# A change to a kernel

A Trainium2 kernel in raw Bass. Each change is traced through the code before it is run; then its result is given, and at the end why.

## The inputs

From the reference program:

~~~python
D_MODEL = 1024
BATCH = 1
SEQ = 256
DEPTH = 1
HEAD_DIM = 64
MIX_WIDTH = D_MODEL
FOX_WIDTH = MIX_WIDTH // 2
SB_WIDTH = MIX_WIDTH - FOX_WIDTH
N_FOX_HEADS = FOX_WIDTH // HEAD_DIM
N_SB_HEADS = SB_WIDTH // HEAD_DIM
IN_PROJ_WIDTH = 3 * FOX_WIDTH + 3 * SB_WIDTH + N_FOX_HEADS
Q_BLOCK = 128
N_MEM = 256
N_XATTN_HEADS = 4
XATTN_HEAD_DIM = D_MODEL // N_XATTN_HEADS
N_GROUPS = 4
EXPERTS_PER_GROUP = 4
N_EXPERTS = N_GROUPS * EXPERTS_PER_GROUP
TOP_K_IN_GROUP = 2
D_FF_EXPERT = D_MODEL // 4
EPS = 1e-6
DEPTH_2 = 2
GRID_W = 64
CTX_LEN = 256
F_GROUPS = 4
F_GROUP_DIM = D_MODEL // 16
F_WIDTH = F_GROUPS * F_GROUP_DIM
M_HEADS = 4
M_HEAD_DIM = 3 * D_MODEL // 32
M_WIDTH = M_HEADS * M_HEAD_DIM
M_CHUNK = 64
K_CONV = 5
A_HEADS = 4
A_NOPE = 64
A_ROPE = 32
A_V = 3 * D_MODEL // 32
A_WIDTH = A_HEADS * A_V
Q_LORA = D_MODEL // 4
KV_LORA = D_MODEL // 8
ROPE_THETA = 10000.0
MLP_HIDDEN = 4 * D_MODEL
MIX_WIDTH_2 = F_WIDTH + M_WIDTH + A_WIDTH
_drawn_inputs = setup_inputs
def setup_inputs(seed=0):
    out = dict(first_inputs(seed))
    for name, value in second_inputs(seed + 1).items():
        if name != "x":
            out[name + "_2"] = value
    return out
def setup_inputs(seed=0):
    import zlib
    import numpy as np
    out = dict(_drawn_inputs(seed))
    spreads = {}
    factors = {'norm_fox_out': 2.827,
     'norm_sb_out': 2.868,
     'norm_xattn': 8.0,
     'norm_mem': 8.0,
     'norm_ffn': 3.016,
     'b_router_group': 64.0,
     'b_router_expert': 6.702,
     'norm_final': 2.692,
     'g_norm1_2': 8.0,
     'g_norm2_2': 4.611,
     'g_mlstm_2': 27.814,
     'g_q_norm_2': 8.0,
     'g_kv_norm_2': 8.0}
    for name, (base, spread) in spreads.items():
        noise = np.random.default_rng([zlib.crc32(name.encode()), seed]).standard_normal(out[name].shape)
        drawn = base * np.exp(spread * noise) if base else spread * noise
        out[name] = __import__('jax').numpy.asarray(drawn.astype(out[name].dtype))
    for name, factor in factors.items():
        out[name] = (out[name] * factor).astype(out[name].dtype)
    return out
~~~

## The kernel

This version passes the check below. Parts that the changes do not touch are left out, as marked.

~~~python
from contextlib import ExitStack
import numpy as np
import concourse.bass as bass
from concourse import mybir
F32 = mybir.dt.float32
F32R = mybir.dt.float32r
ALU = mybir.AluOpType
ACT = mybir.ActivationFunctionType
AX_X = mybir.AxisListType.X
P = 128
D = 1024
KT = D // P
# ... lines 13 to 19 left out
MH = 4
MD = 96
# ... lines 22 to 29 left out
CTX, LAT, ALL = slice(0, T), slice(T, 2 * T), slice(0, 2 * T)
# ... lines 31 to 54 left out
COL = {}
_at = 0
for _name, _n in _COLS:
    COL[_name] = (_at, _n)
    _at += _n
N_COLS = _at
# ... lines 61 to 70 left out
NORM, SQ_AT, ADD_AT, STEPS, HALVES = {}, {}, {}, {}, {}
_sq = _add = 0
for _i, (_name, _steps, _halves) in enumerate(NORM_LIST):
    NORM[_name], STEPS[_name], HALVES[_name] = _i, _steps, _halves
# ... lines 75 to 107 left out
class Jobs:
    def __init__(self):
        self.first, self.engines, self.counted = {}, [], []
    def add(self, phase, count, engine, counted=True):
# ... lines 112 to 118 left out
    def emptied(self, n):
        engine = self.engines[n]
        if engine.startswith("mlstm"):
            return "ml_sum", MH * (int(engine[-1]) + 1)
        return f"job_emptied_{engine}", self.engines[: n + 1].count(engine)
# ... lines 124 to 137 left out
def build(nc, w_stream, table_in, small_in, x_in, mem_in, ctx_in, out):
    with ExitStack() as stack:
        sems = {}
        def S(name):
            if name not in sems:
                sems[name] = stack.enter_context(nc.semaphore(name))
            return sems[name]
        base = (nc.sbuf_base + 31) // 32 * 32
        top = [0]
        def at(name, shape, off, dtype=F32):
            n = int(np.prod(shape[1:]))
            return nc.alloc_sbuf_tensor_at(name, list(shape), dtype, offset=base + 4 * off)
        def take(n):
            top[0] += n
            return top[0] - n
        table = at("table", [P, N_COLS], take((N_COLS + 7) // 8 * 8))
# ... lines 154 to 159 left out
        sq_at = take(5 * 512)
        sq = at("sq", [P, 5, 512], sq_at)
        rows_at = take(5 * 512)
# ... lines 163 to 167 left out
        rstd = at("rstd", [P, 2 * T], take(2 * T))
        small = at("small", [P, 256], take(256))
        modv = at("modv", [P, 192], take(192))
        gmod = at("gmod", [P, 2 * NL, 16], take(64))
        cparts = at("cparts", [P, 100], take(104), F32R)
        gcol = at("gcol", [P, 2, 4, MH], take(32))
# ... lines 174 to 180 stand in the diff
        heads = at("heads", [P, KT, T], w0 + 6144)
        kx = at("kx", [P, KT, T], w0 + 8192)
        vx = at("vx", [P, TB, D], w0 + 10240)
        sbt = [at(f"sbt{i}", [P, 4, 512], w0 + 12288 + i * 2048) for i in range(2)]
        qx = at("qx", [P, KT, T], w0)
        gates = at("gates", [P, NE, T], w0)
        eg = at("eg", [P, 512], w0 + 4096)
        hidh = at("hidh", [P, 2, T], w0 + 4608, F32R)
        hidl = at("hidl", [P, 2, T], w0 + 5120, F32R)
        qkp = at("qkp", [MD, 8, TB, 260], w0)
        qa = at("qa", [MD, MH, 512], w0)
# ... lines 192 to 207 stand in the diff
        prob = [sq[:, i, :] for i in range(2)]
        probT = [sq[:, 2 + i, :] for i in range(2)]
        fa = sq[:, 0:2, :].rearrange("p a (b c) -> p a b c", b=TB)
        rows = [rows_buf[32 * d:32 * d + MH] for d in range(2)]
        bank = [stack.enter_context(nc.psum_tensor(f"bank{i}", [P, 512], F32)) for i in range(8)]
        def tab(name, rows=P):
            a, n = COL[name]
            return table[0:rows, a:a + n]
# ... lines 216 to 218 left out
        ident, ones = tab("ident"), tab("ones")
        row_ident = [ident[32 * d:32 * d + MH, 32 * d:32 * d + MH] for d in range(2)]
        m_ge = tab("m_ge").rearrange("p (k t) -> p k t", k=2)
# ... lines 222 to 224 left out
            def link(self, ins):
                ins.then_inc(self.sem, 1)
                self.n += 1
                self.eng.wait_ge(self.sem, self.n if self.more is None else self.more + self.n)
# ... lines 229 to 237 left out
        def emptied(ins, engine):
            ins.then_inc(S(f"job_emptied_{engine}"), 1)
        def wait_emptied(eng, phase, j):
            sem, count = JOBS.emptied(JOBS.number(phase, j))
# ... lines 242 to 244 left out
        def mlb(l, i):
            return JOBS.number(f"mlstm_{l}", i) % 4
        def ml_args(l, h, kb, d):
            if l == 0:
                return 2 * (4 * h + kb) + d + 1
# ... lines 250 to 255 stand in the diff
            sp.dma_start(table[:, 0:N_EARLY], table_in[:, 0:N_EARLY]).then_inc(S("early_in"), 16)
            sp.dma_start(res[:, :, LAT], x_in).then_inc(S("x_in"), 16)
            for s in range(RING):
                sp.dma_start(ring[:, s, :], w_stream[s]).then_inc(S(f"piece_in{s}"), 16)
            sp.dma_start(table[:, N_EARLY:], table_in[:, N_EARLY:]).then_inc(S("table_in"), 16)
            sp.dma_start(res[:, :, CTX], mem_in).then_inc(S("mem_in"), 16)
# ... lines 262 to 266 left out
            sp.wait_ge(S("norm_out"), normed("fin2")[1])
# ... lines 268 to 270 left out
        def _(pool):
            pool.wait_ge(S("u_v"), normed("mem")[1])
            pool.dma_start(res[:, :, CTX], ctx_in).then_inc(S("ctx_in"), 16)
# ... lines 274 to 277 left out
        def _(act):
            ch = Chain(act, "act_step")
            hi_at = [0]
            def hi_part(s, landed, used):
# ... lines 282 to 284 left out
                act.activation(wh[:, s, :], ring[:, s, :], ACT.Copy).then_inc(S("w_hi"), 1)
# ... lines 286 to 294 left out
            def square(name, t, src, p, n, after=True):
                if name.startswith("head"):
                    dst = sq[0:p, 4, 0:n]
                elif t == 0 and name not in LOOPED:
                    dst = sq[0:p, 3, 0:n]
                else:
                    dst = sq[0:p, t % 2, 0:n]
                    if t >= 3:
                        act.wait_ge(S("norm_add"), ADD_AT[name] + t - 2)
                if len(src.shape) == 3:
                    dst = dst.rearrange("p (a t) -> p a t", a=src.shape[1])
                act.activation(dst, src, ACT.Square).then_inc(S("norm_sq"), 1)
            def root(name, p, n, width):
                i = NORM[name]
                act.wait_ge(S("norm_ms"), i + 1)
                if i:
                    sem, count = normed(NORM_LIST[i - 1][0])
                    act.wait_ge(S(sem), count)
                ch.link(act.activation(rstd[0:p, 0:n], bank[7][0:p, 0:n], ACT.Ln, bias=tab("eps")[0:p],
                                       scale=1.0 / width))
                act.activation(rstd[0:p, 0:n], rstd[0:p, 0:n], ACT.Exp, scale=-0.5).then_inc(S("norm_rstd"), 1)
# ... lines 316 to 319 left out
            def round_u(name, i, parts, ready=None):
                sem, count = ready or ("u_v", value_count(name, i))
# ... lines 322 to 344 left out
            def transposed(i):
# ... lines 346 to 348 left out
                act.activation(probT[i % 2], bank[6][:, :], ACT.Copy).then_inc(S("sm_pt"), 1)
            def log1p_rows(src, dst, sem_in, count, sem_out):
# ... lines 351 to 353 left out
                act.activation(dst, dst, ACT.Ln, bias=1.0).then_inc(S(sem_out), 1)
            act.preload_act_table_set("natural_log_exp_and_others")
            act.wait_ge(S("early_in"), 16)
            act.activation(small[:, 64:80], tab("c"), ACT.Exp, scale=-1.0).then_inc(S("c_exp"), 1)
# ... lines 358 to 390 left out
            for h in range(NF + 1):
                if h < NF:
# ... lines 393 to 398 left out
                    act.activation(t[:, 0, :], t[:, 0, :], ACT.Ln, bias=1.0).then_inc(S("sb_ln"), 1)
                if h >= 1:
                    g = h - 1
                    act.wait_ge(S("sb_arg"), g + 1)
                    act.activation(sbt[g % 2][:, 3, :], sbt[g % 2][:, 2, :], ACT.Exp).then_inc(S("sb_w"), 1)
# ... lines 404 to 439 left out
            act.activation(logit_rows[0:20, :], bank[6][0:20, 0:T], ACT.Identity,
                           bias=tab("b_route", 20)).then_inc(S("rt_rows"), 1)
# ... lines 442 to 446 left out
            act.activation(rt[:, :, 22:23], rt[:, :, 23:24], ACT.Exp).then_inc(S("rt_exp"), 1)
            for e in range(NE // 2):
                act.wait_ge(S("gate_full"), e + 1)
                act.activation(gates[:, 2 * e:2 * e + 2, :], bank[4 + e % 2][:, :].rearrange("p (a t) -> p a t", a=2),
                               ACT.Copy).then_inc(S("gate_in"), 1)
            split(S_MOE + 2)
            with act.Fori(0, NE // 2) as i:
                done = AHEAD
                for e, (gate_end, up_end) in enumerate(((1, 3), (11, 13))):
# ... lines 456 to 461 left out
                    act.activation(hidh[:, :, :].rearrange("p a t -> p (a t)"), eg[:, :],
                                   ACT.Copy).then_inc(S("moe_hi"), 1)
# ... lines 464 to 482 left out
            for l in range(NL):
# ... lines 484 to 486 left out
                if l == 0:
                    act.wait_ge(S("ctx_in"), 16)
                    act.wait_ge(S("norm_out"), normed("fin1")[1])
                    for k in range(KT):
                        square("n1_0", k, res[:, k, :], P, 512)
                root(f"n1_{l}", P, 2 * T, D)
                round_mod(l, 0)
                for d in range(2):
                    log1p_rows(rows[d][:, 1, :], rows[d][:, 2, :], "ml_f", 2 * l + d + 1, "ml_ln")
                for j in range(8):
                    split(p0 + j + AHEAD)
                    b = full(act, f"mqk_{l}", j)
                    if j < 4 and l:
                        last = act.activation(qkp[:, j, 1, 2:258], b[0:MD, 0:T], ACT.Copy)
                    else:
                        last = act.activation(qkp[:, j, :, 2:258],
                                              b[0:MD, :].rearrange("p (s t) -> p s t", s=2), ACT.Copy)
                    emptied(last, "act")
# ... lines 505 to 511 stand in the diff
                    emptied(act.activation(mo[:, j, cols], b[0:MD, 0:n], ACT.Sigmoid), "act")
                for j in range(8):
                    cc = cols if j < 4 else ALL
                    act.wait_ge(S("conv_sum"), 8 * l + j + 1)
                    act.activation(qc[:, j, cc], qc[:, j, cc], ACT.Silu).then_inc(S("conv_done"), 1)
                act.preload_act_table_set("natural_log_exp_and_others")
                for j in range(2):
                    split(p0 + 16 + j + AHEAD)
                    b = full(act, f"cq_{l}", j)
                    emptied(act.activation(cq[:, j, cols], b[:, 0:n], ACT.Copy), "act")
                split(p0 + 18 + AHEAD)
                b = full(act, f"ckv_{l}", 0)
                emptied(act.activation(ckv[:, :], b[:, :], ACT.Copy), "act")
                split(p0 + 19 + AHEAD)
                b = full(act, f"ckv_{l}", 1)
                emptied(act.activation(kr[:, :], b[0:MD, :], ACT.Copy), "act")
# ... lines 528 to 537 left out
                for d in range(2):
                    act.wait_ge(S("gcol_full"), 2 * l + d + 1)
                    act.activation(gcol[:, d, :, :], bank[4 + d][:, 0:16].rearrange("p (a b) -> p a b", a=4),
                                   ACT.Copy).then_inc(S("gcol_in"), 1)
# ... lines 542 to 550 left out
                for j in range(4):
                    b = full(act, f"va_{l}", j)
                    emptied(act.activation(va[:, j, :], b[:, 0:384], ACT.Copy), "act")
                for s in range(n // T):
                    sc = slice(cols.start + s * T, cols.start + (s + 1) * T)
                    for ft in range(2):
                        b = full(act, f"fa{s}_{l}", ft)
                        emptied(act.activation(fa[:, ft, :, :], b[:, :].rearrange("p (a t) -> p a t", a=2),
                                               ACT.Copy), "act")
                    for ft in range(2):
                        b = full(act, f"fy{s}_{l}", ft)
                        emptied(act.activation(yf[:, ft, sc], b[:, 0:T], ACT.Copy), "act")
                units = range(UNIT0["mctx0"], UNIT0["mlat1"]) if l == 0 else range(UNIT0["mlat1"], len(UNITS))
                for i in range(units.start, units.stop + 1):
                    if i < units.stop:
                        softmax(i)
                    if i > units.start:
                        transposed(i - 1)
# ... lines 569 to 626 stand in the diff
                    wait_emptied(act, f"out_{l}", m)
                    square(f"n2_{l}", m, res[:, m, cols], P, n)
                root(f"n2_{l}", P, n, D)
                round_mod(l, 1)
                for half, name in enumerate("ab"):
                    pu = p0 + N_IN2 + N_OUT2 + half * 32
                    b0, f0 = JOBS.number(f"up{name}_{l}"), JOBS.full(JOBS.number(f"up{name}_{l}"))
                    h0 = (2 * l + half) * MC
                    split(pu + AHEAD - 1)
                    with act.Fori(0, MC // 4) as i:
                        for j in range(4):
                            split_turn(i, 4, pu, j + AHEAD, j + AHEAD)
                            act.wait_ge(S("job_full"), i * 4 + (f0 + j))
                            r = sq[:, j % 2, 0:n]
                            v = sq[:, 2 + j % 2, 0:n]
# ... lines 642 to 654 left out
                    else:
# ... lines 656 to 658 left out
                        def down_squares(i, fixed=None):
                            for j in range(2):
# ... lines 661 to 666 left out
                                act.activation(sq[:, j, 0:n], src, ACT.Square).then_inc(S("norm_sq"), 1)
# ... lines 668 to 677 left out
        def _(pe):
            begun = []
            def mm(*operands, **flags):
                ins = pe.matmul(*operands, **flags)
                if begun:
                    begun.clear()
                    ins.then_inc(S("piece_used"), 1)
                return ins
            def claim(phase, j=0):
                n = JOBS.number(phase, j)
                if n >= 4:
                    sem, count = JOBS.emptied(n - 4)
# ... lines 690 to 731 left out
            def token_major(phase, j, n, c0):
                b = claim(phase, j)
                for p in range(2):
                    parts(n + p)
                    for tb in range(TB):
                        for k in range(4):
                            t = slice(c0 + tb * P, c0 + (tb + 1) * P)
                            last = prod_t(b[:, tb * T:(tb + 1) * T], n + p, k * T, T, uh[:, 4 * p + k, t],
                                          ul[:, 4 * p + k, t], p + tb + k == 0, p == 1 and k == 3,
                                          skip_group_check=True)
# ... lines 742 to 834 left out
            for h in range(NF + 2):
# ... lines 836 to 857 left out
                if h == 2:
                    pe.wait_ge(S("sm_out"), NF)
                    norm("fox", P, T)
                    pe.wait_ge(S("norm_rstd"), NORM["fox"] + 1)
# ... lines 862 to 950 left out
            for l in range(NL):
# ... lines 952 to 962 left out
                few_rows(p0 - 1, bank[4], ALL, f"n1_{l}").then_inc(S("ml_g_full"), 1)
# ... lines 964 to 991 left out
                pe.wait_ge(S("norm_rstd"), NORM[f"cq_{l}"] + 1)
                norm(norm_ckv, P, 512)
                pe.wait_ge(S("norm_out"), normed(f"cq_{l}")[1])
# ... lines 995 to 1008 left out
                pe.wait_ge(S("norm_out"), normed(f"ckv_{l}")[1])
# ... lines 1010 to 1018 left out
                for s in range(n // T):
# ... lines 1020 to 1027 left out
                    for ft in range(2):
                        b = claim(f"fy{s}_{l}", ft)
                        wait_emptied(pe, f"fa{s}_{l}", ft)
                        for nb in range(TB):
                            mm(b[:, 0:T], fa[:, ft, nb, 0:P], cn[:, nb, :], start=(nb == 0), stop=False)
                            last = mm(b[:, 0:T], fa[:, ft, nb, P:2 * P], sn[:, nb, :], start=False, stop=(nb == 1))
# ... lines 1034 to 1037 left out
                for i in range(units.start, units.stop + 2):
                    if i < units.stop:
                        scores(i)
                    if units.start < i <= units.stop:
                        transposes(i - 1)
                    if i >= units.start + 2:
# ... lines 1044 to 1095 stand in the diff
                s = p0 + N_IN2
                for m in range(KT):
                    b = claim(f"out_{l}", m)
                    for k, (xh, xl, nr) in enumerate(srcs):
# ... lines 1100 to 1108 left out
                for half, name in enumerate("ab"):
                    pu = p0 + N_IN2 + N_OUT2 + half * 32
                    b0 = JOBS.number(f"up{name}_{l}")
# ... lines 1112 to 1139 left out
        def _(dve):
            ch = Chain(dve, "dve_step")
            tt, ts, stt = dve.tensor_tensor, dve.tensor_scalar, dve.scalar_tensor_tensor
            lo_at = [0]
            def lo_part(s, count):
                dve.wait_ge(S("w_hi"), count)
                tt(wl[:, s, :], ring[:, s, :], wh[:, s, :].bitcast(F32), ALU.subtract).then_inc(S("w_lo"), 1)
# ... lines 1147 to 1153 left out
            def add_square(name, t, p, n):
# ... lines 1155 to 1158 left out
                tt(sq[0:p, 3, 0:n], sq[0:p, 3, 0:n], sq[0:p, t % 2, 0:n], ALU.add).then_inc(S("norm_add"), 1)
# ... lines 1160 to 1170 left out
            def norm(name, steps):
                dve.wait_ge(S("norm_rstd"), NORM[name] + 1)
                done = []
                for i, (parts, lows) in enumerate(steps):
                    for o, src, g, r in parts:
                        last = stt(o, src, g, r, ALU.mult, ALU.mult)
                    last.then_inc(S("u_v"), 1)
# ... lines 1178 to 1230 left out
            tt(cp[:, :, 2:4], silu_c, cp[:, :, 0:2].bitcast(F32), ALU.subtract).then_inc(S("c_parts"), 1)
# ... lines 1232 to 1241 left out
            ts(crow[:, 0, :], bank[6][0:NF, 0:T], tab("b_forget", NF), None, ALU.add).then_inc(S("fox_f"), 1)
# ... lines 1243 to 1247 left out
            ts(crow[:, 4, :], crow[:, 3, :], -1.0, None, ALU.mult).then_inc(S("fox_c"), 1)
# ... lines 1249 to 1256 left out
            for h in range(NF + 2):
                if h < NF:
                    t = sbt[h % 2]
                    dve.wait_ge(S("sb_ln"), h + 1)
                    stt(t[:, 1, :], bank[4 + h % 2][:, :], 0.0, t[:, 0, :], ALU.max,
                        ALU.add).then_inc(S("sb_softplus"), 1)
                    dve.wait_ge(S("sb_softplus"), h + 1)
                    logs = t[:, 1, :].rearrange("p (k t) -> p k t", k=2)
                    stt(logs, m_ge[:, :, 0:T], 0.0, logs, ALU.is_ge, ALU.mult).then_inc(S("sb_log"), 1)
                if 1 <= h <= NF:
                    g = h - 1
                    dve.wait_ge(S("sb_t"), g + 1)
                    tt(sbt[g % 2][:, 2, :].rearrange("p (k t) -> p k t", k=2),
                       bank[6][:, :].rearrange("p (k t) -> p k t", k=2), m_ge[:, :, 0:T],
                       ALU.add).then_inc(S("sb_arg"), 1)
# ... lines 1272 to 1278 left out
                if h == 4:
                    dve.wait_ge(S("norm_rstd"), NORM["fox"] + 1)
                    g = tab("g_fox")
                    for j in range(4):
                        stt(uv[:, j, LAT], heads[:, j, :], g[:, j:j + 1], rstd[:, 0:T], ALU.mult,
                            ALU.mult).then_inc(S("u_v"), 1)
# ... lines 1285 to 1333 left out
            ts(nbest, best, -1.0, None, ALU.mult).then_inc(S("rt_max"), 1)
# ... lines 1335 to 1345 left out
            tt(diff, m2, m1, ALU.subtract).then_inc(S("rt_diff"), 1)
# ... lines 1347 to 1357 left out
            ts(hidl[:, 0, 0:P], ones, 0.0, None, ALU.mult).then_inc(S("moe_lo"), 1)
# ... lines 1359 to 1361 left out
            with dve.Fori(0, NE // 2) as i:
# ... lines 1363 to 1374 left out
                for e, (gate_end, up_end) in enumerate(((1, 3), (11, 13))):
# ... lines 1376 to 1383 left out
                    tt(eg[:, :], bank[5][:, :], eg[:, :], ALU.mult).then_inc(S("moe_v"), 1)
# ... lines 1385 to 1411 left out
            dve.wait_ge(S("norm_rstd"), NORM["fin1"] + 1)
# ... lines 1413 to 1415 left out
            last.then_inc(S("norm_out"), 1)
            def norm_mod(l, k2):
# ... lines 1418 to 1431 left out
                norm(f"n{k2 + 1}_{l}", steps)
            for l in range(NL):
# ... lines 1434 to 1439 left out
                bg = tab(f"b_g_{l}")
                for d in range(2):
                    dve.wait_ge(S("ml_g_full"), l + 1)
                    ri, rf = slice(32 * d, 32 * d + MH), slice(64 + 32 * d, 64 + 32 * d + MH)
                    ts(rows[d][:, 0, :], bank[4][ri, :], bg[ri, :], None, ALU.add)
# ... lines 1445 to 1450 stand in the diff
                    dve.wait_ge(S("ml_ln"), 2 * l + d + 1)
                    ch.link(stt(rr[:, 1, :], rr[:, 1, :], 0.0, rr[:, 2, :], ALU.min, ALU.subtract))
                    if d == 0:
                        runs = [(slice(0, 512), False)]
# ... lines 1455 to 1462 left out
                    scan(2, 1, ALU.add)
                    ch.link(tt(rr[:, 0, :], rr[:, 0, :], rr[:, 2, :], ALU.subtract))
                    scan(3, 0, ALU.max)
                    ch.link(tt(rr[:, 4, :], rr[:, 2, :], rr[:, 3, :], ALU.add))
                    ts(rr[:, 3, :], rr[:, 3, :], -1.0, None, ALU.mult).then_inc(S("ml_rows"), 1)
# ... lines 1468 to 1490 left out
                dve.wait_ge(S("norm_rstd"), NORM[f"cq_{l}"] + 1)
                for j in range(2):
                    last = stt(cq[:, j, cols], cq[:, j, cols], g[:, j:j + 1], rstd[:, 0:n], ALU.mult, ALU.mult)
                last.then_inc(S("norm_out"), 1)
                dve.wait_ge(S("norm_rstd"), NORM[f"ckv_{l}"] + 1)
                stt(ckv[:, :], ckv[:, :], tab(f"g_kvn_{l}"), rstd[:, :], ALU.mult, ALU.mult).then_inc(S("norm_out"), 1)
                for h in range(MH + 1):
                    b = full(dve, f"rot_{l}", h)
                    o = qa[:, h, LAT] if h < MH else kr[:, LAT]
                    t1 = sq[0:MD, 2 + h // 2, (h % 2) * T:(h % 2 + 1) * T]
                    tt(t1, b[0:MD, 0:T], tab("sin", MD), ALU.mult)
                    ch.link(tt(o, o, tab("cos", MD), ALU.mult))
                    emptied(tt(o, o, t1, ALU.add), "dve")
                dve.wait_ge(S("job_emptied_dve"), JOBS.emptied(JOBS.number(f"rot_{l}", MH))[1])
                for h in range(MH):
                    last = dve.tensor_copy(ka[64:96, h, :], kr[64:96, :])
# ... lines 1507 to 1510 left out
                        neg_max(i)
                        divide(i)
                    if i >= units.start + 2:
                        out_of(i - 2)
# ... lines 1515 to 1574 stand in the diff
                    for which, cc in ((1, CTX), (0, LAT)):
                        if l and which:
                            continue
                        c = 2 * (l * 48 + 8 * chunk + m) + which
                        src = b[:, cc] if l == 0 else b[:, 0:T]
                        last = stt(res[:, m, cc], src, modv[:, c:c + 1], res[:, m, cc], ALU.mult, ALU.add)
                    return last
                for m in range(KT):
                    split(p0 + N_IN2 + out_piece(m) + AHEAD)
                    b = full(dve, f"out_{l}", m)
                    emptied(gated(l, m, b, 2), "dve")
# ... lines 1586 to 1592 left out
                for half, name in enumerate("ab"):
# ... lines 1594 to 1612 left out
                    def down_turn(i, fixed=None):
# ... lines 1614 to 1629 left out
                        if nxt:
                            for j in range(2):
                                dve.wait_ge(S("norm_sq"), i * 2 + (SQ_AT[nxt] + j + 1))
                                dve.wait_ge(S("norm_add"), i * 2 + (ADD_AT[nxt] + j))
                                tt(sq[:, 3, 0:n], sq[:, 3, 0:n], sq[:, j, 0:n], ALU.add).then_inc(S("norm_add"), 1)
# ... lines 1635 to 1643 left out
            dve.wait_ge(S("norm_rstd"), NORM["fin2"] + 1)
# ... lines 1645 to 1647 left out
            last.then_inc(S("norm_out"), 1)
def pack(inputs):
# ... lines 1650 to 1683 left out
    for l in range(NL):
# ... lines 1685 to 1690 left out
        rows = [(640 + MD * j, MD) for j in range(4)] + [(256 + MD * j, MD) for j in range(4)] + [(0, P), (P, P)]
# ... lines 1692 to 1700 left out
    table = np.zeros((P, N_COLS), np.float32)
    def put(name, a, rows=P):
# ... lines 1703 to 1773 left out
def kernel(**inputs):
# ... lines 1775 to 1778 left out
    args = [nc.dram_tensor(f"in_{n}", a.shape, F32, kind="ExternalInput").ap() for n, a in arrays.items()]
# ... lines 1780 to 1784 left out
~~~

## The check

Each version is built for the chip and then run in the instruction-level simulator with its race detector on. The run must end, and the outputs must be finite and agree with the reference within bounds. A version can fail by a data race, a semaphore race, a deadlock, NaN or inf, wrong values, a read of memory that it has not written, or a refusal by the build. The simulator fills memory that was never written with NaN and refuses most reads of bytes that still belong to an earlier tile.

## Change 1, to the kernel above

~~~diff
--- before.py
+++ after.py
@@ -174,7 +174,7 @@
         ring = at("ring", [P, RING, PIECE], take(RING * PIECE))
         wh = at("wh", [P, RING, PIECE], take(RING * PIECE), F32R)
         wl = at("wl", [P, RING, PIECE], take(RING * PIECE), F32R)
-        w0 = take(16448)
+        w0 = take(16464)
         assert base + 4 * top[0] <= nc.sbuf_top, (base + 4 * top[0], nc.sbuf_top)
         qk = at("qk", [P, 16, T], w0)
         v1 = at("v1", [P, TB, D], w0 + 4096)
@@ -192,16 +192,16 @@
         ka = at("ka", [MD, MH, 512], w0 + 2048)
         ml = at("ml", [P, 8, 512], w0)
         qc = at("qc", [MD, 8, 512], w0 + 4160)
-        mv = at("mv", [P, 4, 384], w0 + 8256)
-        mo = at("mo", [MD, MH, 512], w0 + 9792)
-        va = at("va", [P, 4, 384], w0 + 11840)
-        yfh = at("yfh", [P, 2, 512], w0 + 11840, F32R)
-        pf = at("pf", [P, 2, 512], w0 + 13376)
+        mv = at("mv", [P, 4, MH, MD + 1], w0 + 8256)
+        mo = at("mo", [MD, MH, 512], w0 + 9808)
+        va = at("va", [P, 4, 384], w0 + 11856)
+        yfh = at("yfh", [P, 2, 512], w0 + 11856, F32R)
+        pf = at("pf", [P, 2, 512], w0 + 13392)
         yf = pf
-        cq = at("cq", [P, 2, 512], w0 + 14400)
-        ckv = at("ckv", [P, 512], w0 + 15424)
-        kr = at("kr", [MD, 512], w0 + 15936)
-        ya = at("ya", [MD, MH, 512], w0 + 14400)
+        cq = at("cq", [P, 2, 512], w0 + 14416)
+        ckv = at("ckv", [P, 512], w0 + 15440)
+        kr = at("kr", [MD, 512], w0 + 15952)
+        ya = at("ya", [MD, MH, 512], w0 + 14416)
         hh = at("hh", [P, MC, 512], w0, F32R)
         hl = at("hl", [P, MC, 512], w0 + 8192, F32R)
         rt = small[:, 96:224].rearrange("p (b c) -> p b c", b=TB)
@@ -250,6 +250,8 @@
             return 2 * 4 * MH + 2 * (2 * h + kb - 2) + d + 1
         def out_piece(m):
             return (10 * m + 9) // 8
+        rb, arg = [ml[:, d, :] for d in range(2)], [ml[:, 4 + d, :] for d in range(2)]
+        den, quot = [ml[MD:MD + 1, 2 + d, :] for d in range(2)], [ml[0:MD, 6 + d, :] for d in range(2)]
         block = stack.enter_context(nc.Block())
         @block.sync
         def _(sp):
@@ -505,7 +507,8 @@
                 split(p0 + 11 + AHEAD)
                 for j in range(4):
                     b = full(act, f"mv_{l}", j)
-                    emptied(act.activation(mv[:, j, :], b[:, 0:384], ACT.Copy), "act")
+                    emptied(act.activation(mv[:, j, :, 0:MD], b[:, 0:384].rearrange("p (h d) -> p h d", h=MH), ACT.Copy),
+                            "act")
                 for j in range(4):
                     split(p0 + 12 + j + AHEAD)
                     b = full(act, f"mo_{l}", j)
@@ -569,58 +572,66 @@
                 for h in range(MH):
                     round_u(f"y_{l}", h, [(uh[0:MD, h, cols], ya[:, h, cols], None)],
                             ("sm_out", UNIT0[f"mlat{l}"] + TB * (h + 1)))
-                rb, em = [ml[:, d, :] for d in range(2)], [ml[0:MD, 2 + d, :] for d in range(2)]
-                arg, den = [ml[:, 4 + d, :] for d in range(2)], [ml[0:MD, 6 + d, :] for d in range(2)]
-                def head_root(h):
-                    root(f"head_{l}_{h}", MD, n, MD)
                 def head_round(h):
                     round_u(f"y_{l}", MH + h if h < MH - 1 else 9, [(uh[0:MD, MH + h, cols], mo[:, h, cols], None)])
-                for h in range(MH):
-                    g = l * MH + h
+                def head_ln(h):
+                    act.wait_ge(S("ml_v"), 4 * (l * MH + h + 1))
                     for d in range(2):
-                        act.wait_ge(S("ml_b"), 4 * g + d + 1)
-                        act.activation(rb[d][:, cols], bank[6][:, cols], ACT.Copy).then_inc(S("ml_b_in"), 1)
-                    for d in range(2):
-                        act.wait_ge(S("ml_b"), 4 * g + 2 + d + 1)
-                        act.activation(em[d][:, cols], bank[6][0:MD, cols], ACT.Copy).then_inc(S("ml_b_in"), 1)
-                    if h:
-                        act.wait_ge(S("ml_sum"), g)
-                        square(f"head_{l}_{h - 1}", 0, den[0][:, cols], MD, n)
-                    for kb in range(4):
-                        for d in range(2):
-                            if kb >= 2 or l == 0:
-                                act.wait_ge(S("ml_arg"), ml_args(l, h, kb, d))
-                            if kb >= 2:
-                                act.wait_ge(S("ml_v"), 4 * g + kb - 1)
-                            bias = gcol[:, d, kb, h:h + 1]
-                            e = sq[:, 2 * (kb % 2) + d, :]
-                            if kb < 2:
-                                if l == 0:
-                                    act.activation(e[:, CTX], arg[d][:, CTX], ACT.Exp, bias=bias)
-                                last = act.activation(e[:, LAT], rb[d][:, LAT], ACT.Exp, bias=bias)
-                            else:
-                                last = act.activation(e[:, LAT], arg[d][:, LAT], ACT.Exp, bias=bias)
-                            last.then_inc(S("ml_e"), 1)
-                        if h and kb == 1:
-                            head_root(h - 1)
-                        if h and kb == 2:
-                            head_round(h - 1)
-                    act.wait_ge(S("ml_v"), 4 * (g + 1))
-                    for d in range(2):
-                        last = act.activation(den[d][:, cols], bank[mlb(l, 2 * d + 1)][0:MD, cols], ACT.Abs)
+                        b = bank[mlb(l, 2 * (h % 2) + d)]
+                        last = act.activation(den[d][:, cols], b[MD:MD + 1, cols], ACT.Abs)
                     ch.link(last)
                     for d in range(2):
                         act.activation(den[d][:, cols], den[d][:, cols], ACT.Ln,
-                                       bias=tab("tiny", MD)).then_inc(S("ml_ln2"), 1)
+                                       bias=table[MD:MD + 1, COL["tiny"][0]:COL["tiny"][0] + 1]).then_inc(S("ml_ln2"), 1)
+                def head_exp(h):
                     for d in range(2):
-                        act.wait_ge(S("ml_min"), 2 * g + d + 1)
+                        act.wait_ge(S("ml_min"), 2 * (l * MH + h) + d + 1)
                         act.activation(den[d][:, cols], den[d][:, cols], ACT.Exp).then_inc(S("ml_rden"), 1)
-                act.wait_ge(S("ml_sum"), (l + 1) * MH)
-                square(f"head_{l}_{MH - 1}", 0, den[0][:, cols], MD, n)
-                head_root(MH - 1)
+                def head_square(h):
+                    act.wait_ge(S("ml_sum"), l * MH + h + 1)
+                    square(f"head_{l}_{h}", 0, quot[0][:, cols], MD, n)
+                def exps(h, kb):
+                    for d in range(2):
+                        if kb >= 2 or l == 0:
+                            act.wait_ge(S("ml_arg"), ml_args(l, h, kb, d))
+                        if 4 * (l * MH + h) + kb >= 2:
+                            act.wait_ge(S("ml_v"), 4 * (l * MH + h) + kb - 1)
+                        bias = gcol[:, d, kb, h:h + 1]
+                        e = sq[:, 2 * (kb % 2) + d, :]
+                        if kb < 2:
+                            if l == 0:
+                                act.activation(e[:, CTX], arg[d][:, CTX], ACT.Exp, bias=bias)
+                            last = act.activation(e[:, LAT], rb[d][:, LAT], ACT.Exp, bias=bias)
+                        else:
+                            last = act.activation(e[:, LAT], arg[d][:, LAT], ACT.Exp, bias=bias)
+                        last.then_inc(S("ml_e"), 1)
+                for h in range(MH):
+                    for d in range(2):
+                        c = 2 * (l * MH + h) + d + 1
+                        act.wait_ge(S("ml_b"), c)
+                        act.activation(rb[d][:, cols], bank[6][:, cols], ACT.Copy).then_inc(S("ml_b_in"), 1)
+                    exps(h, 0)
+                    if h:
+                        head_ln(h - 1)
+                    if h >= 2:
+                        head_round(h - 2)
+                    exps(h, 1)
+                    if h:
+                        head_exp(h - 1)
+                    exps(h, 2)
+                    if h:
+                        head_square(h - 1)
+                    exps(h, 3)
+                    if h:
+                        root(f"head_{l}_{h - 1}", MD, n, MD)
+                head_ln(MH - 1)
+                head_round(MH - 2)
                 for j in range(2):
                     round_u(f"y_{l}", 7 + j, [(yfh[:, j, cols], yf[:, j, cols], None)],
                             JOBS.emptied(JOBS.number(f"fy1_{l}" if l == 0 else f"fy0_{l}", j)))
+                head_exp(MH - 1)
+                head_square(MH - 1)
+                root(f"head_{l}_{MH - 1}", MD, n, MD)
                 head_round(MH - 1)
                 for m in range(KT):
                     split(p0 + N_IN2 + out_piece(m) + AHEAD)
@@ -1044,52 +1055,67 @@
                         weighted(i - 2)
                 pe.wait_ge(S("sm_out"), units.stop)
                 pe.wait_ge(S("conv_done"), 8 * l + 8)
+                def spread(h, d):
+                    g = l * MH + h
+                    if d:
+                        pe.wait_ge(S("ml_b_in"), 2 * g + 1)
+                    elif g >= 2:
+                        pe.wait_ge(S("ml_sum"), g - 1)
+                    mm(bank[6][:, cols], row_ident[d][:, h:h + 1].to_broadcast([MH, P]), rows[d][:, 3, cols],
+                       start=True, stop=True).then_inc(S("ml_b"), 1)
+                def keys(h, kb):
+                    kk = 4 * (l * MH + h) + kb
+                    if kk >= 2:
+                        pe.wait_ge(S("ml_p"), kk - 1)
+                    tc = cols if kb < 2 else LAT
+                    mm(bank[4 + kb % 2][:, tc], qc[:, 4 + h, kb * P:(kb + 1) * P], qc[:, h, tc],
+                       start=True, stop=True).then_inc(S("ml_s"), 1)
+                def values(h, kb):
+                    kk = 4 * (l * MH + h) + kb
+                    pe.wait_ge(S("ml_p"), kk + 1)
+                    tc = cols if kb < 2 else LAT
+                    for d in range(2):
+                        b = bank[mlb(l, 2 * (h % 2) + d)]
+                        last = mm(b[0:MD + 1, tc], mv[:, kb, h, :], sq[:, 2 * (kb % 2) + d, tc],
+                                  start=(kb == 0), stop=(kb == 3), skip_group_check=True)
+                    last.then_inc(S("ml_v"), 1)
+                def head_m(h):
+                    g = l * MH + h
+                    if g:
+                        pe.wait_ge(S("norm_rstd"), NORM[f"head_{l}_{h - 1}"] + 1 if h else NORM[f"n1_{l}"] + 1)
+                    pe.wait_ge(S("ml_b_in"), 2 * min(g + 2, (l + 1) * MH))
+                    for d in range(2):
+                        mm(bank[7 - d][MD:MD + 1, cols], row_ident[d][:, h:h + 1], rows[d][:, 4, cols],
+                           start=True, stop=True).then_inc(S("ml_m"), 1)
+                def head_spread(h):
+                    for d in range(2):
+                        pe.wait_ge(S("ml_rden"), 2 * (l * MH + h) + d + 1)
+                        mm(bank[7 - d][0:MD, cols], ones[MD:MD + 1, 0:MD], den[d][:, cols],
+                           start=True, stop=True).then_inc(S("ml_bc"), 1)
                 for h in range(MH):
-                    g = l * MH + h
-                    def spread(what, d):
-                        c = 4 * g + 2 * (what - 3) + d
-                        if c:
-                            pe.wait_ge(S("ml_b_in"), c)
-                        m = P if what == 3 else MD
-                        mm(bank[6][0:m, cols], row_ident[d][:, h:h + 1].to_broadcast([MH, m]),
-                           rows[d][:, what, cols], start=True, stop=True).then_inc(S("ml_b"), 1)
-                    def keys(kb):
-                        kk = 4 * g + kb
-                        if kk >= 2:
-                            pe.wait_ge(S("ml_p"), kk - 1)
-                        tc = cols if kb < 2 else LAT
-                        mm(bank[4 + kb % 2][:, tc], qc[:, 4 + h, kb * P:(kb + 1) * P], qc[:, h, tc],
-                           start=True, stop=True).then_inc(S("ml_s"), 1)
-                    def values(kb):
-                        kk = 4 * g + kb
-                        pe.wait_ge(S("ml_p"), kk + 1)
-                        tc = cols if kb < 2 else LAT
-                        for d in range(2):
-                            p = sq[:, 2 * (kb % 2) + d, :]
-                            mm(bank[mlb(l, 2 * d)][0:MD, tc], mv[:, kb, h * MD:(h + 1) * MD], p[:, tc],
-                               start=(kb == 0), stop=(kb == 3), skip_group_check=True)
-                            last = mm(bank[mlb(l, 2 * d + 1)][0:MD, tc], ones[:, 0:MD], p[:, tc],
-                                      start=(kb == 0), stop=(kb == 3), skip_group_check=True)
-                        last.then_inc(S("ml_v"), 1)
-                    spread(3, 0)
-                    keys(0)
-                    spread(3, 1)
-                    keys(1)
-                    spread(4, 0)
-                    spread(4, 1)
-                    if h == 0:
+                    spread(h, 0)
+                    keys(h, 0)
+                    spread(h, 1)
+                    keys(h, 1)
+                    if h:
+                        head_m(h - 1)
+                        if h >= 2:
+                            pe.wait_ge(S("ml_sum"), l * MH + h - 1)
+                    else:
                         for j in range(4):
                             claim(f"mlstm_{l}", j)
-                    else:
-                        pe.wait_ge(S("ml_sum"), g)
-                    values(0)
+                    values(h, 0)
+                    if h:
+                        head_spread(h - 1)
+                    keys(h, 2)
+                    values(h, 1)
                     if h:
                         norm(f"head_{l}_{h - 1}", MD, n)
-                    keys(2)
-                    values(1)
-                    keys(3)
-                    values(2)
-                    values(3)
+                    keys(h, 3)
+                    values(h, 2)
+                    values(h, 3)
+                head_m(MH - 1)
+                head_spread(MH - 1)
                 norm(f"head_{l}_{MH - 1}", MD, n)
                 srcs = [(uh[0:MD, j, cols], ul[0:MD, j, cols], MD) for j in range(8)] \
                     + [(yfh[:, j, cols], yfl[:, j, cols], P) for j in range(2)]
@@ -1445,6 +1471,7 @@
                     ts(rows[d][:, 1, :], bank[4][rf, :], bg[rf, :], None, ALU.add).then_inc(S("ml_f"), 1)
                 dve.wait_ge(S("ml_f"), 2 * l + 2)
                 dve.memset(qkp[:, :, :, 0:2], 0.0)
+                dve.memset(mv[:, :, :, MD:MD + 1], 1.0)
                 ch.link(dve.memset(qkp[:, :, :, 258:260], 0.0))
                 def gate_rows(d):
                     rr = rows[d]
@@ -1515,60 +1542,71 @@
                 dve.wait_ge(S("sm_out"), units.stop)
                 for h in range(MH):
                     rest(f"y_{l}", h, [(ul[0:MD, h, cols], ya[:, h, cols], uh[0:MD, h, cols], None)])
-                rb, em = [ml[:, d, :] for d in range(2)], [ml[0:MD, 2 + d, :] for d in range(2)]
-                arg, den = [ml[:, 4 + d, :] for d in range(2)], [ml[0:MD, 6 + d, :] for d in range(2)]
                 masks = [m_ge[:, :, 1:T + 1], tab("m_le").rearrange("p (k t) -> p k t", k=2)]
                 gm = tab(f"g_ml_{l}", MD)
+                def args(h, kb):
+                    if kb < 2 and l:
+                        return
+                    for d in range(2):
+                        if kb:
+                            dve.wait_ge(S("ml_e"), 2 * (4 * (l * MH + h) + kb - 1) + d + 1)
+                        tc = CTX if kb < 2 else LAT
+                        tt(arg[d][:, tc], rb[d][:, tc], masks[d][:, kb % 2, :], ALU.add).then_inc(S("ml_arg"), 1)
+                def weigh(h, kb):
+                    kk = 4 * (l * MH + h) + kb
+                    tc = cols if kb < 2 else LAT
+                    dve.wait_ge(S("ml_s"), kk + 1)
+                    for d in range(2):
+                        e = sq[:, 2 * (kb % 2) + d, :]
+                        dve.wait_ge(S("ml_e"), 2 * kk + d + 1)
+                        last = stt(e[:, tc], bank[4 + kb % 2][:, tc], MD ** -0.5, e[:, tc], ALU.mult, ALU.mult)
+                    last.then_inc(S("ml_p"), 1)
+                def head_min(h):
+                    for d in range(2):
+                        c = 2 * (l * MH + h) + d + 1
+                        dve.wait_ge(S("ml_ln2"), c)
+                        dve.wait_ge(S("ml_m"), c)
+                        stt(den[d][:, cols], den[d][:, cols], -1.0, bank[7 - d][MD:MD + 1, cols], ALU.mult,
+                            ALU.min).then_inc(S("ml_min"), 1)
+                def head_sum(h):
+                    for d in range(2):
+                        dve.wait_ge(S("ml_bc"), 2 * (l * MH + h) + d + 1)
+                        ch.link(dve.tensor_copy(quot[d][:, cols], bank[7 - d][0:MD, cols]))
+                        last = tt(quot[d][:, cols], bank[mlb(l, 2 * (h % 2) + d)][0:MD, cols], quot[d][:, cols], ALU.mult)
+                    ch.link(last)
+                    tt(quot[0][:, cols], quot[0][:, cols], quot[1][:, cols], ALU.add).then_inc(S("ml_sum"), 1)
                 def head_value(h):
                     dve.wait_ge(S("norm_rstd"), NORM[f"head_{l}_{h}"] + 1)
-                    d0 = den[0][:, cols]
-                    stt(d0, d0, gm[:, h:h + 1], rstd[0:MD, 0:n], ALU.mult, ALU.mult).then_inc(S("norm_out"), 1)
+                    q = quot[0][:, cols]
+                    stt(q, q, gm[:, h:h + 1], rstd[0:MD, 0:n], ALU.mult, ALU.mult).then_inc(S("norm_out"), 1)
                     dve.wait_ge(S("norm_out"), normed(f"head_{l}_{h}")[1])
-                    tt(mo[:, h, cols], d0, mo[:, h, cols], ALU.mult).then_inc(S("u_v"), 1)
+                    tt(mo[:, h, cols], q, mo[:, h, cols], ALU.mult).then_inc(S("u_v"), 1)
                 def head_rest(h):
                     rest(f"y_{l}", MH + h if h < MH - 1 else 9,
                          [(ul[0:MD, MH + h, cols], mo[:, h, cols], uh[0:MD, MH + h, cols], None)])
                 for h in range(MH):
-                    g = l * MH + h
-                    def args(kb):
-                        if kb < 2 and l:
-                            return
-                        for d in range(2):
-                            c = ml_args(l, h, kb, d)
-                            if kb:
-                                dve.wait_ge(S("ml_e"), 2 * (4 * g + kb - 1) + d + 1)
-                            tc = CTX if kb < 2 else LAT
-                            tt(arg[d][:, tc], rb[d][:, tc], masks[d][:, kb % 2, :], ALU.add).then_inc(S("ml_arg"), 1)
-                    dve.wait_ge(S("ml_b_in"), 4 * g + 2)
-                    args(0)
-                    for kb in range(4):
-                        kk = 4 * g + kb
-                        tc = cols if kb < 2 else LAT
-                        dve.wait_ge(S("ml_s"), kk + 1)
-                        for d in range(2):
-                            e = sq[:, 2 * (kb % 2) + d, :]
-                            dve.wait_ge(S("ml_e"), 2 * kk + d + 1)
-                            last = stt(e[:, tc], bank[4 + kb % 2][:, tc], MD ** -0.5, e[:, tc], ALU.mult, ALU.mult)
-                        last.then_inc(S("ml_p"), 1)
-                        if kb < 3:
-                            args(kb + 1)
-                        if h and kb == 2:
-                            head_value(h - 1)
-                        if h and kb == 3:
-                            head_rest(h - 1)
-                    dve.wait_ge(S("ml_v"), 4 * (g + 1))
-                    dve.wait_ge(S("ml_b_in"), 4 * g + 4)
-                    for d in range(2):
-                        dve.wait_ge(S("ml_ln2"), 2 * g + d + 1)
-                        stt(den[d][:, cols], den[d][:, cols], -1.0, em[d][:, cols], ALU.mult,
-                            ALU.min).then_inc(S("ml_min"), 1)
-                    for d in range(2):
-                        dve.wait_ge(S("ml_rden"), 2 * g + d + 1)
-                        last = tt(den[d][:, cols], bank[mlb(l, 2 * d)][0:MD, cols], den[d][:, cols], ALU.mult)
-                    ch.link(last)
-                    tt(den[0][:, cols], den[0][:, cols], den[1][:, cols], ALU.add).then_inc(S("ml_sum"), 1)
+                    dve.wait_ge(S("ml_b_in"), 2 * (l * MH + h) + 2)
+                    args(h, 0)
+                    weigh(h, 0)
+                    args(h, 1)
+                    if h:
+                        head_min(h - 1)
+                    weigh(h, 1)
+                    args(h, 2)
+                    if h:
+                        head_sum(h - 1)
+                    if h >= 2:
+                        head_rest(h - 2)
+                    weigh(h, 2)
+                    args(h, 3)
+                    weigh(h, 3)
+                    if h:
+                        head_value(h - 1)
+                head_min(MH - 1)
+                head_rest(MH - 2)
                 for j in range(2):
                     rest(f"y_{l}", 7 + j, [(yfl[:, j, cols], yf[:, j, cols], yfh[:, j, cols], None)])
+                head_sum(MH - 1)
                 head_value(MH - 1)
                 head_rest(MH - 1)
                 def gated(l, m, b, chunk):
~~~

### Trace

1. Hunks in order.
- `w0 = take(16464)`: the work region grows by 16 words.
- `mv` becomes `[P, 4, MH, MD + 1]`; `mo`, `va`, `yfh`, `pf`, `cq`, `ckv`, `kr` and `ya` move by 16 words.
- `rb`, `arg`, `den`, `quot` become shared views of `ml`; `den` is now one row at partition 96.
- ACT's `mv` copy leaves column 96 of each head free.
- ACT's mLSTM loop is pipelined by one head. The `em` copies go, and `ml_b_in` counts 2 per head.
- PE: `spread`, `keys`, `values` with M=97, and new `head_m` and `head_spread` on banks 6 and 7.
- DVE: a memset of the ones column of `mv`, and new `head_min` and `head_sum`.

2. Layout. `mv` holds 4\*4\*97 = 1552 words, and 8256+1552 = 9808, where `mo` starts. Then 9808+2048 = 11856, +1536 = 13392, +1024 = 14416, +1024 = 15440, +512 = 15952, +512 = 16464. `ya` also ends at 16464. Growth is 64 bytes per partition. `RING`, `PIECE` and `N_COLS` are left out, so the total cannot be formed.

3. Who writes column 96 of `mv`? `dve.memset(mv[:, :, :, MD:MD + 1], 1.0)` precedes a linked memset on the same FIFO engine and follows the `ml_g_full` wait. That wait puts it behind the previous layer's PE reads of `hl`. The values matmul therefore has a written ones column.

4. Operands. `ones[MD:MD+1, 0:MD]` with `den[d]` is K=1 at partition 96 on both sides. `head_m` writes one row at partition 96. The Trainium skill's TensorE page allows tile starts 0/32/64/96. `head_min` has one SBUF and one PSUM input, both at 96. The `tiny` bias is now read at row 96. Its `put` is left out, but the table is zero-filled, so a missing value would be 0, not NaN.

5. Value banks. Head 0 uses mlstm jobs 0 and 1, head 1 uses 2 and 3, head 2 uses 0 and 1 again. Before `values(2, 0)` comes `pe.wait_ge(S("ml_sum"), l * MH + h - 1)`, that is 1 at l=0: head 0 is summed. For head 3 it is 2. All four jobs are claimed at h=0, and the `out` jobs wait for `MH * (l + 1)`. These close.

6. Bank 6. `spread(1, 0)` at g=1 takes no wait. PE has passed `values(0, 0)`, which needs `ml_p` 1, and DVE reached that only after `ml_b_in` 2, so both copies are out of the bank. At g=2 the wait is `ml_sum` 1, after `head_sum(0)` read the bank. `head_m(h-1)` waits for `ml_b_in` 2(g+2), which covers both spreads of head h. For the last head the `min` caps it at 2(l+1)MH.

7. Bank 7. `head_m(1)` waits for `norm_rstd` of head 0, so the root has read the bank. `head_spread` waits for `ml_rden`, behind `ml_min`. The norm needs the square, which is behind `ml_sum`. No two engines meet there.

8. Deadlock, trip h=1. ACT: copies, exps 0, ln(0) on `ml_v` 4, exps 1, exp(0) on `ml_min`, exps 2, square(0) on `ml_sum`, exps 3, root(0). DVE: weigh 0, min(0), weigh 1, args 2, sum(0) on `ml_bc`, weigh 2, args 3, weigh 3, value(0). PE: `head_m(0)`, values 0, `head_spread(0)`, keys 2, values 1, norm(0), keys 3. Norm(0) needs square(0), which needs exps 2 and sum(0). Exps 2 needs args 2 and `ml_v` 5, both earlier. There is no cycle. After the loop, rounds and rests run in the same order: 2, yf 0, yf 1, 3.

9. Slots of `sq`. `exps(h, kb)` waits for `ml_v` 4g+kb-1, where the values two steps back finished reading the slot. `den` is rewritten by ln(1) only after square(0) passed `ml_sum`, hence after PE read it. `quot` is linked between copy and multiply.

10. `rb` read after write on ACT. ACT writes `rb[0]`, waits for `ml_b` 2g+2, writes `rb[1]`, then calls `exps(h, 0)`. Which wait orders `rb[1]` before its reader `act.activation(e[:, LAT], rb[d][:, LAT], ACT.Exp, bias=bias)` at d=1?

At l=0, ACT waits for `ml_arg`. DVE computes those args after `ml_b_in` 2g+2, which both copies have raised, so the order holds.

At l=1, the test `if kb >= 2 or l == 0` is false for kb=0, and `args` returns at `if kb < 2 and l`. Take h=0, g=4. `rb[0]` is covered: the second spread waited for `ml_b_in` 9 before raising `ml_b` to 10. `rb[1]` raises `ml_b_in` to 10, but ACT waits for nothing that depends on 10. The only wait left is `ml_v` >= 15, already satisfied by layer 0's values. Exp d=0 follows, then Exp d=1 reads `rb[1]`, two instructions after its write.

11. Did the removed block hold that order? Formerly ACT waited for `ml_b` 4g+3 before the `em` copy, and PE raised it only after `ml_b_in` 4g+2, so both `rb` copies were complete. That wait left with `em`. At h=1 (g=5) the new wait is `ml_v` 19, which also depends only on head 0. The hole is in every head of layer 1.

12. Does queue order suffice? The Trainium skill's VectorE page measures same-engine read-after-write as stale without a semaphore, and includes a ScalarE case. It also says one intervening DVE op removed the staleness there; for this ScalarE pair it gives no such guarantee. The kernel itself links ACT's Ln to Exp through `ch.link`, which suggests the detector wants a wait. The Exp at d=0 is an intervening instruction, not an ordering.

13. Weighing. Layout, bank reuse and handshakes close. The unordered pair is ACT's write of `rb[1]` and ACT's Exp read in layer 1, on every schedule. The forecast is a data race report there. Values would probably come out right in simulator order, so the detector should speak first.

Verdict before the run: it fails with a data race (chance of passing: 14 in 100).

### Result

The version failed with a data race.

~~~text
RaceCondition: Single-core race (core 0)
READ(ml_85) without proper synchronization with prior op WRITE(ml_85) which is Activation instruction #1054, but this READ is only synchronized with Activation instructions through #1053.
Prior Instruction I-2139 : ACT Activation wait:S[ml_b]>=10 out=[dt.float32@ml_85_set+768:[[4096, 128], [1, 256]]] in=[dt.float32@bank6_set+256:[[512, 128], [1, 256]], 0, 1, 0] func=ActivationFunctionType.Copy  update:S[ml_b_in]++1
Current Instruction I-2143 : ACT Activation wait:S[ml_v]>=15 out=[dt.float32@sq_55_set+768:[[2560, 128], [1, 256]]] in=[dt.float32@ml_85_set+768:[[4096, 128], [1, 256]], dt.float32@gcol_66_set+16:[[32, 128], [1, 1]], 1, 0] func=ActivationFunctionType.Exp  update:S[ml_e]++1
~~~

## Trying a fix

Step 10 found this fault. The prior write, I-2139 (`ml_b` >= 10), is the `rb[1]` copy at g=4; the read, I-2143 (`ml_v` >= 15), is Exp at d=1, synchronized only through #1053. ACT must wait for `ml_b_in` 2g+2, here 10, before `exps(h, 0)`.

~~~diff
--- before.py
+++ after.py
@@ -611,4 +611,5 @@
                         act.wait_ge(S("ml_b"), c)
                         act.activation(rb[d][:, cols], bank[6][:, cols], ACT.Copy).then_inc(S("ml_b_in"), 1)
+                    act.wait_ge(S("ml_b_in"), 2 * (l * MH + h) + 2)
                     exps(h, 0)
                     if h:
~~~

ACT's two copies per head raise `ml_b_in` to exactly 2g+2, so the wait orders both `rb` writes before the first Exp in every head of both layers. The increments are already issued by ACT, so no cycle arises, and the space does not change. Later increments follow the wait. The remaining risk is a second fault later in layer 1, or wrong values from the ones column or the `tiny` bias at row 96, whose table entry is not printed. Chance of passing: 86 in 100.

The patched version passed the check.

The pass confirms the missing wait as the fault; it does not test each head of layer 1 alone, and the patched version was not run on a chip. The patch cures the fault: each Exp on `rb` now comes after both copies have completed. In layer 0 it repeats an order that `ml_arg` already gives. At l=1 it gives up only the overlap of the second copy with the first Exp. The pipeline by one head stays, and no other place needs mending.

## Why change 1 failed

The rule is that a read on the same engine, as here on ACT, needs a wait or an explicit drain that covers the write. Before the change the `em` copies supplied it, through their wait for `ml_b`. The Trainium skill's VectorE page shows such reads stale on trn2 for adjacent instructions. Here the d=0 Exp lies between, and on that page one intervening DVE op removed the staleness, so harm on a chip is unclear.

The trace in hindsight. Steps 10 and 11 decided it, and both hold: the first found the pair that the message prints, the second the protection that went with `em`. The patched version's pass settles, for the simulator, what rested on left-out lines: the space total of step 2, the order of the `mv` memset against `hl` in step 3, and the `tiny` row of step 4. Step 12's doubt about an Exp standing between write and read is settled for the checker, which does not count it as an ordering; for the chip it stays open. The runs showed no second fault.

To carry over. When a change removes copies from a software pipeline, list the waits that went with them, and check for every layer and branch that a later read on the same engine still has a wait covering the last write, not only the one before it.
